# A change to a kernel

A Trainium2 kernel in raw Bass. Each change is traced through the code before it is run; then its result is given, and at the end why.

## The inputs

From the reference program:

~~~python
D_MODEL = 1024
BATCH = 1
SEQ = 256
DEPTH = 1
CHUNK = 64
RWKV_HEAD_DIM = 64
RWKV_WIDTH = D_MODEL
RWKV_HEADS = RWKV_WIDTH // RWKV_HEAD_DIM
CONV_WIDTH = D_MODEL
CONV_KERNEL = 31
DECAY_LORA = D_MODEL // 16
A_LORA = D_MODEL // 16
V_LORA = D_MODEL // 32
G_LORA = D_MODEL // 8
D_FF = -(-8 * D_MODEL // (3 * 256)) * 256
N_IN_COLS = 3 * RWKV_WIDTH + 2 * CONV_WIDTH + 2 * D_MODEL
RMS_EPS = 1e-6
LN_EPS = 1e-5
GN_EPS = 64e-5
DEPTH_2 = 2
N_MIXERS = 2
N_SSD = (DEPTH_2 + 1) // 2
N_FOX = DEPTH_2 // 2
EPS = 1e-6
SSD_EXPAND = 2
SSD_D_INNER = SSD_EXPAND * D_MODEL
SSD_HEAD_DIM = 64
SSD_HEADS = SSD_D_INNER // SSD_HEAD_DIM
SSD_GROUPS = 4
SSD_HPG = SSD_HEADS // SSD_GROUPS
SSD_STATE = 128
SSD_CONV = 4
SSD_CHUNK = 128
SSD_CONV_DIM = SSD_D_INNER + 2 * SSD_GROUPS * SSD_STATE
SSD_IN_DIM = SSD_D_INNER + SSD_CONV_DIM + SSD_HEADS
FOX_HEAD_DIM = 64
FOX_HEADS = D_MODEL // FOX_HEAD_DIM
FOX_D = FOX_HEADS * FOX_HEAD_DIM
FOX_IN_DIM = 4 * FOX_D + FOX_HEADS
def setup_inputs(seed=0):
    out = dict(first_inputs(seed))
    for name, value in second_inputs(seed + 1).items():
        if name != "x":
            out[name + "_2"] = value
    return out
def setup_inputs(seed=0):
    import zlib
    import numpy as np
    out = dict(_drawn_inputs(seed))
    spreads = {}
    factors = {'decay_w1': 4.08,
     'decay_w2': 4.126,
     'k_k': 2.744,
     'gn_b': 8.0,
     'conv_b': 4.208,
     'conv_ln_b': 8.0,
     'mix_norm_g_2': 6.533,
     'ffn_norm_g_2': 8.0,
     'ssd_conv_b_2': 7.052,
     'ssd_d_2': 145.309,
     'ssd_norm_g_2': 8.0,
     'fox_b_f_2': 12.407,
     'fox_q_norm_g_2': 88.845,
     'fox_k_norm_g_2': 34.262,
     'ffn_conv_b_2': 8.0,
     'final_norm_g_2': 22.673}
    for name, (base, spread) in spreads.items():
        noise = np.random.default_rng([zlib.crc32(name.encode()), seed]).standard_normal(out[name].shape)
        drawn = base * np.exp(spread * noise) if base else spread * noise
        out[name] = __import__('jax').numpy.asarray(drawn.astype(out[name].dtype))
    for name, factor in factors.items():
        out[name] = (out[name] * factor).astype(out[name].dtype)
    return out
~~~

## The kernel

This version passes the check below. Parts that the changes do not touch are left out, as marked.

~~~python
import itertools
from contextlib import ExitStack
import concourse.bass as bass
from concourse import mybir
F32 = mybir.dt.float32
F32R = mybir.dt.float32r
ALU = mybir.AluOpType
ACT = mybir.ActivationFunctionType
AX_X = mybir.AxisListType.X
P = 128
T = 256
D = 1024
KC = D // P
# ... lines 14 to 20 left out
RWKV_HEADS, HEAD = 16, 64
CHUNK = 32
NCHUNK = T // CHUNK
CONV_TAPS, PE_PAIRS = 31, 2
# ... lines 25 to 51 left out
def build(nc, a, out):
    ctx = ExitStack()
    with ctx:
        sems = {}
        def sem(name):
            if name not in sems:
                sems[name] = ctx.enter_context(nc.semaphore(name))
            return sems[name]
# ... lines 60 to 72 left out
        ident = sb("ident", [P, P])
# ... lines 74 to 84 left out
        bonus = small[0:RWKV_HEADS, :]
# ... lines 86 to 98 left out
        def slot(i):
            return pj[:, 8 * i:8 * i + 8, :]
        R, K, V, U, GATE, BK, KK, A, TMP, W, G = 0, 1, 2, 3, 4, 5, 7, 8, 9, 10, 11
        ZR, ZC, OUT1 = K, A, R
        SQ = GATE
        mix_tmp, rate_tmp = slot(BK), slot(BK + 1)
        unmixed = [slot(BK), slot(BK + 1), sub[:, 0:8, :]]
        y_hi = nc.alloc_sbuf_tensor_at("y_hi", [P, KC, T], F32R, offset=arena_base + 8 * BK * T * 4)
        y_lo = nc.alloc_sbuf_tensor_at("y_lo", [P, KC, T], F32R, offset=arena_base + 8 * (BK + 1) * T * 4)
        PE_TILES, NDIAG, DIAG_LEAD = 2 * PE_PAIRS, 24, 8
        diag = [slot(ZC)[:, i // 4, HEAD * (i % 4):HEAD * (i % 4) + HEAD] for i in range(NDIAG)]
        Z_EARLY, Z_CHUNK = 2, (2, 2, 2, 2, 1, 1, 1, 3)
# ... lines 111 to 118 stand in the diff
        w2 = pj[:, 8 * V:8 * V + 12, :].rearrange("p a b -> p (a b)")
        LORA = 8
        lora_w, lora_a, lora_g = sub[0:64, LORA, :], sub[64:128, LORA, :], sub[:, LORA + 1, :]
        bk = pj[:, 40:56, :].rearrange("p a b -> p (a b)").rearrange("p (k c j s) -> p k c j s", k=KC, c=NCHUNK, j=2)
        region = pj[:, 72:88, :].rearrange("p a b -> p (a b)")
        lab_t = region[:, 0:RWKV_HEADS * T // 4]
        side = [slice(64 * q, 64 * q + 64) for q in range(2)]
        quarter = [slice(CHUNK * r, CHUNK * r + CHUNK) for r in range(4)]
        g_buf = [region[side[q], 0:1024].rearrange("p (h n) -> p h n", h=RWKV_HEADS) for q in range(2)]
        uv = [region[side[q], 1024:2048] for q in range(2)]
        inverse = region[:, 2048:3072].rearrange("p (c m h t) -> p c m h t", c=NCHUNK, m=2, h=2)
# ... lines 130 to 133 left out
        mt = flat_sub[:, 1024:2048].rearrange("p (s t) -> p s t", t=CHUNK)
# ... lines 135 to 180 left out
        NS, FOX_UNITS, O_GROUP = 4, 16, 4
# ... lines 182 to 185 left out
        def fox_unit(i):
            q, r = divmod(i, O_GROUP)
            first = 2 * O_GROUP * (q // 2) + 4 * (r // 2) + r % 2
            return q % 2, (first, first + 2), 2 * O_GROUP * q + first % (2 * O_GROUP)
# ... lines 190 to 196 left out
        pb = [ctx.enter_context(nc.psum_tensor(f"pb{i}", [P, 512], F32)) for i in range(8)]
        def u_rows(c, r):
            v = uv[c % 2][CHUNK:2 * CHUNK, :].rearrange("p (m r h v) -> p r m h v", m=2, r=4, h=2)
            return v[:, r].rearrange("p m h v -> p m (h v)")
        def u_out(r):
# ... lines 202 to 207 stand in the diff
        def cols(ap, first):
            v = ap.rearrange("(k p) n -> p k n", p=P)
            return lambda u: [(c, v[:, :, bass.ds(first + UNIT_COLS * u + c.start, HALF)]) for c in halves]
# ... lines 211 to 230 left out
        L = {}
# ... lines 232 to 288 left out
                body(u, u % 2, u == n - 1)
        def nth(ly, u, p, table):
            return table[u] if isinstance(u, int) else table[p] + (u - p) * ((table[p + 2] - table[p]) // 2)
# ... lines 292 to 298 stand in the diff
            def body(u, p, last):
                part = u % ly.k_split if isinstance(u, int) else 0
                k0, nk = (ly.first_k(u), ly.nkc[u]) if isinstance(u, int) else (0, KC)
                first, final = part == 0, part == ly.k_split - 1
# ... lines 303 to 374 left out
        def raw_piece(ly, u, s, nk, m):
            if ly.name == "ug" and u % PE_PAIRS == 0:
                pair = raw[s][:, 0:nk, 2 * P * (m // 2):2 * P * (m // 2) + 2 * P]
# ... lines 378 to 381 left out
        def act_head(act, ly, u, p, m):
            s = (ly.u0 + p) % 2
            nk = ly.nkc[u] if isinstance(u, int) else KC
            if m % (M_PER_UNIT // 2) == 0:
                half = m // (M_PER_UNIT // 2)
                act.wait_ge(sem(f"landed{s}{half}"), nth(ly, u, p, ly.landed[half]))
            if ly.name == "lora_in" and m == 2:
                act.wait_ge(sem("lora_steps"), 5)
            act.wait_ge(sem("block_done"), ly.item0 + M_PER_UNIT * u + m + 1)
            act.activation(piece(ly, u, w_hi[m], nk, m), raw_piece(ly, u, s, nk, m), ACT.Copy).then_inc(sem("w_hi_ready"), 1)
        def dve_rest(dve, ly, u, p, m):
            s = (ly.u0 + p) % 2
            nk = ly.nkc[u] if isinstance(u, int) else KC
            dve.wait_ge(sem("w_hi_ready"), ly.item0 + M_PER_UNIT * u + m + 1)
            dve.tensor_tensor(piece(ly, u, w_lo[m], nk, m), raw_piece(ly, u, s, nk, m), piece(ly, u, w_hi[m], nk, m).bitcast(F32),
                              ALU.subtract).then_inc(sem("w_lo_ready"), 1)
# ... lines 398 to 476 left out
        def load_params(eng, tiles, signal, share=slice(None)):
            for t, p0, m, c, src in list(param_pieces(tiles))[share]:
                eng.dma_start(par_tok[p0:p0 + m, t, c], src).then_inc(sem(signal), 16)
# ... lines 480 to 486 left out
        def _(sp):
            sp.dma_start(x_tok, a["x"][0].rearrange("(c p) d -> p c d", p=P)).then_inc(sem("x_loaded"), 16)
            load_params(sp, range(1), "par_first", slice(0, PAR_SHARE))
            for ly in order:
                s0 = ly.u0 % 2
                def body(u, p, last):
                    s = (ly.u0 + p) % 2
                    nk = ly.nkc[u] if isinstance(u, int) else KC
                    for half in range(2):
# ... lines 496 to 502 left out
                        for c, src in parts:
                            dst = raw[s][:, c, :] if ly.by_k else raw[s][:, 0:nk, c]
                            sp.dma_start(dst, src).then_inc(sem(f"landed{s}{half}"), 16)
# ... lines 506 to 511 left out
                if ly.name == "down2":
                    sp.dma_start(gain_last, a["final_norm_g_2"].rearrange("(a d) -> a d", a=1).broadcast_to([P, D])).then_inc(sem("small_loaded"), 16)
                if ly.name == "conv_out":
# ... lines 515 to 517 left out
                    for h in range(2):
                        for i, name in enumerate(("fox_q_norm_g_2", "fox_k_norm_g_2")):
                            sp.dma_start(fox_g[64 * h:64 * h + 64, i:i + 1], a[name][0].rearrange("(d a) -> d a", a=1)).then_inc(sem("small_loaded"), 16)
                        sp.dma_start(d_rows[64 * h:64 * h + 64, :], a["ssd_d_2"][0].rearrange("(a h) -> a h", a=1).broadcast_to([64, SSD_HEADS])).then_inc(sem("small_loaded"), 16)
# ... lines 522 to 537 left out
        def _(pool):
# ... lines 539 to 564 left out
            for b in range(4):
                rows = slice(32 * b, 32 * b + 32)
                link(pool.tensor_copy(g_mask[rows, 0:CHUNK], tri[rows, rows]))
                link(pool.tensor_tensor(g_mask[rows, CHUNK:2 * CHUNK], tri[rows, rows], ident[rows, rows], ALU.subtract))
# ... lines 569 to 574 left out
                add(i, i + 2)
            add(0, 4)
            pool.tensor_tensor(sub[:, 0, :], sub[:, 0, :], sub[:, 1, :], ALU.add).then_inc(sem("sq_added"), 1)
# ... lines 578 to 583 stand in the diff
                pool.dma_start(lt[quarter[r]], sub_in[quarter[r]].rearrange("s (y t) -> y s t", t=CHUNK)).then_inc(sem("sub_dma"), 16)
# ... lines 585 to 590 stand in the diff
                        pool.wait_ge(sem("glu_silu_raw"), FC * n + 2 * u + m + 1)
                        pool.tensor_tensor(s_tile[m], s_tile[m], rstd[:, :], ALU.mult).then_inc(sem("glu_silu"), 1)
                units(pool, ly, body)
            silu_tiles(L["up0"], 0)
            ACS_OUT = 96
            def decay_piece(i):
                c, hq = divmod(i, 8)
                src = acs_dram[c].rearrange("(a h) l -> a (h l)", a=1)[:, 4 * P * hq:4 * P * hq + 4 * P]
                if i >= 2:
                    pool.wait_ge(sem(f"decay_landed{i % 2}"), 16 * (i // 2))
                pool.dma_start(att[i % NATT].rearrange("p h l -> p (h l)"), src.broadcast_to([P, 4 * P])).then_inc(sem(f"decay_landed{i % 2}"), 16)
# ... lines 602 to 609 left out
            for h in range(2):
                src = acs_dram[2].rearrange("(a m t) l -> t a m l", a=1, t=2)[h]
                pool.dma_start(eab[64 * h:64 * h + 64, :, :], src.broadcast_to([64, SSD_Z, P])).then_inc(sem("sub_dma"), 16)
# ... lines 613 to 620 left out
            pool.dma_start(key_bias[1].rearrange("p h k -> p (h k)"), flat.broadcast_to([P, FOX_HEADS * T])).then_inc(sem("sub_dma"), 16)
# ... lines 622 to 628 left out
        def _(act):
# ... lines 630 to 634 left out
            def high(n, k):
                name, o = NORMS[n]
                act.wait_ge(sem("x_ready"), KC * n + k + 1)
                act.activation(x_hi[:, k, :], x_res[:, k, :], ACT.Copy, scale=par_col(name, o + k)).then_inc(sem("x_hi_ready"), 1)
# ... lines 639 to 659 left out
            def mix_keep(i, tiles):
                for k in tiles:
                    first = L["rk"].evac0 + KC * i if i < 2 else L["v"].evac0
                    act.wait_ge(sem("evac_done"), first + k + 1 + BANKS)
# ... lines 664 to 693 left out
            def lora_gate_evac():
                for j in range(4):
                    act.wait_ge(sem("lora2_done"), 4 + j + 1)
                    act.activation(slot(G)[:, 2 * j:2 * j + 2, :], pb[4 + j][:, :], ACT.Copy).then_inc(sem("lora_ready"), 1)
            def keys(tiles):
                for k in tiles:
                    act.activation(slot(KK)[:, k, :], slot(K)[:, k, :], ACT.Copy, scale=par_col("k_k", k)).then_inc(sem("mix_kept"), 1)
            def v_stages(u, m):
# ... lines 702 to 723 left out
                if i == 5:
                    act.wait_ge(sem("cum_ready"), KC)
                    act.activation(slot(W), slot(TMP), ACT.Exp, scale=-EXP_MINUS_HALF).then_inc(sem("decay_ready"), 1)
                    act.wait_ge(sem("decay_ready"), 1)
                    act.activation(slot(TMP), slot(TMP), ACT.Exp, scale=EXP_MINUS_HALF).then_inc(sem("decay_ready"), 1)
                if i == 7:
                    act.wait_ge(sem("bonus_done"), 1)
                    act.activation(bonus, pb[4][0:RWKV_HEADS, 0:T], ACT.Copy).then_inc(sem("bonus_ready"), 1)
# ... lines 732 to 742 left out
            act.activation(slot(GATE), slot(GATE), ACT.Sigmoid).then_inc(sem("gate_ready"), 1)
            def v_rows(c):
                act.wait_ge(sem("v_turned"), c // 4 + 1)
                if c >= 2:
                    act.wait_ge(sem("y2_done"), c - 1)
                go(act.activation(uv[c % 2][0:CHUNK, 0:512], pb[2][quarter[c % 4], :], ACT.Copy))
                act.activation(uv[c % 2][0:CHUNK, 512:1024], pb[3][quarter[c % 4], :], ACT.Copy).then_inc(sem("v_rows"), 1)
            def bk_rows(c):
# ... lines 751 to 754 left out
                act.activation(bk_t[c % 2][:, 512:1024], pb[1][0:64, :], ACT.Copy).then_inc(sem("bk_rows"), 1)
            def scale_keys(c):
                if c:
                    act.wait_ge(sem("bk_turned"), c)
                for k in range(KC):
                    ins = act.activation(keys_scaled[:, k, :], bk[:, k, c, :, :].rearrange("p j s -> p (j s)"), ACT.Copy,
                                         scale=chunk_decay[:, k, c:c + 1])
                    if k < KC - 1:
                        go(ins)
                ins.then_inc(sem("bk_scaled"), 1)
            def tap_weights(q, first, last):
                for s in range(first, last):
                    for c in range(2):
                        n = 2 * (CONV_TAPS * q + s) + c
                        if n >= NDIAG and c == 0:
                            act.wait_ge(sem("tap_summed"), (n - NDIAG) // 2 + 1)
                        act.activation(diag[n % NDIAG], ident2[:, :], ACT.Copy,
                                       scale=par_col("conv_dw_pe", 2 * (CONV_TAPS * q + CONV_TAPS - 1 - s) + c)).then_inc(sem("tap_ready"), 1)
# ... lines 773 to 791 stand in the diff
            scale_keys(1)
# ... lines 793 to 803 stand in the diff
                act.activation(x_buf[:, 1], pb[5][:, 0:P].rearrange("p (m v) -> p m v", m=2), ACT.Copy).then_inc(sem("x_rows_a"), 1)
                if c + 2 < NCHUNK:
                    bk_rows(c + 1)
                if c + 3 < NCHUNK:
                    scale_keys(c + 2)
                for j in range(BANKS + Z_FIRST[c], min(BANKS + Z_FIRST[c + 1], len(L["z"]) * M_PER_UNIT)):
                    z_head(j)
                if c == LN_SUM:
                    act.wait_ge(sem("evac_done"), L["z"].evac0 + BANKS + KC)
                    act.activation(slot(ZR), slot(ZR), ACT.Sigmoid).then_inc(sem("z_ready"), 1)
                if c == LN_VAR:
                    log_exp()
                    act.wait_ge(sem("ln_centred"), 2)
                    act.activation(slot(U), slot(GATE), ACT.Square).then_inc(sem("ln_act"), 1)
                if c == LN_SCALE:
                    act_head(act, L["conv_out"], 0, 0, 0)
                    act.wait_ge(sem("g_done"), NCHUNK)
                    for k in range(KC):
                        if k % 4 == 0:
                            act.wait_ge(sem("ln_ready"), k // 4 + 1)
                        act.activation(slot(GATE)[:, k, :], slot(GATE)[:, k, :], ACT.Silu, scale=par_col("conv_ln_w", k),
                                       bias=par_col("conv_ln_b", k)).then_inc(sem("ln_act"), 1)
# ... lines 826 to 836 stand in the diff
                    act.wait_ge(sem("ln_var"), 1)
                    link(act.activation(rs[:, :], pb[5][:, 0:T], ACT.Ln, bias=eps[:, 1:2], scale=1.0 / D))
                    act.activation(rs[:, :], rs[:, :], ACT.Exp, scale=-0.5).then_inc(sem("ln_act"), 1)
# ... lines 840 to 845 stand in the diff
                return slot(i)[:, 2 * b:2 * b + 2, :].rearrange("p k t -> p (k t)")
            log_exp()
# ... lines 848 to 854 stand in the diff
                        act.activation(slot(U)[:, k, :], slot(G)[:, k, :], ACT.Copy, scale=par_col("gn_w", k)).then_inc(sem("gn_act"), 1)
                if (u, m) == (0, 2):
                    act.wait_ge(sem("gn_var"), 1)
                    for b in range(4):
                        link(act.activation(pair(TMP, b), pb[4 + b][:, :], ACT.Ln, bias=eps[:, 2:3], scale=1.0 / HEAD))
                        act.activation(pair(TMP, b), pair(TMP, b), ACT.Exp, scale=-0.5).then_inc(sem("gn_root"), 1)
                if (u, m) in ((0, 3), (1, 0)):
                    for b in range(2 * u, 2 * u + 2):
                        act.wait_ge(sem("mix_in"), b + 1)
                        for k in (2 * b, 2 * b + 1):
                            act.activation(x_hi[:, k, :], slot(R)[:, k, :], ACT.Copy).then_inc(sem("x_hi_ready"), 1)
            act_layer(act, L["conv_out"], gn_stages, nxt=L["rwkv_out"])
            def mixed_head(j):
                act.wait_ge(sem("mix_in"), 4 + j + 1)
                act.activation(y_hi[:, j, :], slot(ZC)[:, j, :], ACT.Copy).then_inc(sem("x_hi_ready"), 1)
# ... lines 870 to 874 left out
            def branch_squares(i, first, tiles):
                for k in tiles:
                    act.wait_ge(sem("evac_done"), first + k + 1 + BANKS)
# ... lines 878 to 892 left out
            def ffn(n, up, down, nxt=None, down_hook=None):
                src = g_tile if n == 0 else c_tile
                def sig(u, m):
# ... lines 896 to 899 left out
                    act.activation(s_tile[m], src[m], ACT.Silu).then_inc(sem("glu_silu_raw"), 1)
                def head(u, m):
# ... lines 902 to 904 left out
                    act.activation(o, a_tile[m], ACT.Copy).then_inc(sem("act_hi_ready"), 1)
# ... lines 906 to 916 left out
            def residual_rows():
                for i in range(4):
                    act.wait_ge(sem("x_turned"), 4 + i + 1)
                    act.activation(x_last[:, i // 2, UNIT_COLS * (i % 2):UNIT_COLS * (i % 2) + UNIT_COLS], pb[4 + i][:, :], ACT.Copy).then_inc(sem("res_ready"), 1)
# ... lines 921 to 933 left out
            def down0_hook(u, m):
                first = L["down0"].evac0
# ... lines 936 to 994 left out
            def yz_heads(g):
                for m in range(4 * g, 4 * g + 4):
                    act.wait_ge(sem("yn_ready"), m + 1)
                    act.activation(yz_hi[:, m, :], y_ssd[:, m, :], ACT.Copy).then_inc(sem("yz_hi_ready"), 1)
# ... lines 999 to 1070 left out
            def o_head(k):
                act.wait_ge(sem("o_ready"), 2 * (k // O_GROUP + 1))
                act.activation(o_hi[:, k, :], o_fox[:, k, :], ACT.Copy).then_inc(sem("x_hi_ready"), 1)
# ... lines 1074 to 1082 left out
            for i in range(FOX_UNITS + 2):
# ... lines 1084 to 1095 left out
                if i >= 2:
# ... lines 1097 to 1101 left out
                    act.activation(pt[s][:, 0:n], pb[2 + j % 2][:, 0:n], ACT.Copy).then_inc(sem("pt_ready"), 1)
# ... lines 1103 to 1113 left out
            for c in range(2):
# ... lines 1115 to 1124 left out
                act.activation(y, y, ACT.Copy, scale=stat_last[:, 3, c:c + 1]).then_inc(sem("y_tok_ready1"), 1)
        @block.vector
        def _(dve):
# ... lines 1128 to 1206 left out
            def prep(i):
# ... lines 1208 to 1217 left out
                if i == 4:
# ... lines 1219 to 1224 left out
                    dve.nop().then_inc(sem("dve_stages"), 1)
# ... lines 1226 to 1236 left out
                if i == 7:
# ... lines 1238 to 1240 left out
                    dve.nop().then_inc(sem("dve_stages"), 1)
                if i == 8:
                    go(tt(bk_v[:, :, 0, :], chunks(K), chunks(TMP), ALU.mult))
                if i == 9:
                    go(tt(slot(R), slot(R), slot(W), ALU.mult))
                    sync()
                    dve.nop().then_inc(sem("dve_stages"), 1)
# ... lines 1248 to 1302 left out
            def z_evac(first, last):
                for j in range(first, min(last, len(L["z"]) * M_PER_UNIT)):
                    dve.wait_ge(sem("block_done"), L["z"].item0 + j + 1 + BANKS)
                    if j == KC:
                        dve.wait_ge(sem("tap_summed"), CONV_TAPS * PE_PAIRS)
                    o = slot(ZR)[:, j, :] if j < KC else slot(ZC)[:, j - KC, :]
                    tt(o, z_bank(j), rstd[:, :], ALU.mult).then_inc(sem("evac_done"), 1)
# ... lines 1310 to 1316 left out
            dve.nop().then_inc(sem("dve_stages"), 1)
# ... lines 1318 to 1321 left out
            dve.nop().then_inc(sem("dve_stages"), 1)
# ... lines 1323 to 1340 left out
                dve.nop().then_inc(sem("g_masked"), 1)
# ... lines 1342 to 1349 left out
            def mix_rest(i, tiles, src, hi, lo):
                for k in tiles:
                    dve.wait_ge(sem("x_hi_ready"), KC * (i + 1) + k + 1)
                    tt(lo[:, k, :], slot(src)[:, k, :], hi[:, k, :].bitcast(F32), ALU.subtract).then_inc(sem("x_lo_ready"), 1)
            def pair(i, b):
                return slot(i)[:, 2 * b:2 * b + 2, :].rearrange("p k t -> p (k t)")
            cv = slot(GATE)
            for c in range(NCHUNK):
                if c == LN_SCALE:
                    dve.wait_ge(sem("ln_act"), 2)
                    for h in range(2):
                        tt(cv[:, 4 * h:4 * h + 4, :], cv[:, 4 * h:4 * h + 4, :], rs[:, :].unsqueeze(1).broadcast_to([P, 4, T]),
                           ALU.mult).then_inc(sem("ln_ready"), 1)
                for i in range(max(Z_CHUNK[c], Z_CHUNK[c - 1] if c else 0)):
                    if i < Z_CHUNK[c]:
# ... lines 1365 to 1383 stand in the diff
                    mask_products(c + 1)
                    state_sum(c)
# ... lines 1386 to 1388 left out
                if c == LN_SUM:
# ... lines 1390 to 1392 left out
                    tt(cv, cv, rs[:, :].unsqueeze(1).broadcast_to([P, KC, T]), ALU.subtract).then_inc(sem("ln_centred"), 1)
            dve.wait_ge(sem("gn_mean"), 1)
            dve.wait_ge(sem("y_out"), NCHUNK)
            for b in range(4):
                stt(pair(R, b), pb[4 + b][:, :], -1.0 / HEAD, pair(R, b), ALU.mult, ALU.add).then_inc(sem("gn_dve"), 1)
            def gate_conv(u, m):
                o = slot(ZC)[:, M_PER_UNIT * u + m, :]
# ... lines 1400 to 1410 stand in the diff
                        go(tt(pair(R, b), pair(R, b), pair(U, b), ALU.mult))
                if (u, m) == (0, 2):
                    sync()
                    for b in range(4):
                        dve.wait_ge(sem("gn_root"), b + 1)
                        link(tt(pair(R, b), pair(R, b), pair(TMP, b), ALU.mult))
                        tt(pair(R, b), pair(R, b), pair(W, b), ALU.add).then_inc(sem("mix_in"), 1)
                if (u, m) in ((1, 0), (1, 1)):
                    mix_rest(1, range(4 * m, 4 * m + 4), R, x_hi, x_lo)
            dve.wait_ge(sem("z_ready"), 2)
            dve_layer(dve, L["conv_out"], gate_conv, gn_steps, nxt=L["rwkv_out"])
# ... lines 1422 to 1435 left out
            def branch_out(i, src):
                def out_block(u, m):
                    j = M_PER_UNIT * u + m
                    dve.tensor_copy(tile(src, j), pb[m][:, 0:T]).then_inc(sem("evac_done"), 1)
                    if j == KC - 1:
                        dve.wait_ge(sem("evac_done"), L["down0" if i else "w_out"].evac1 + BANKS)
                        tt(sub[:, j, :], tile(src, j), tile(src, j), ALU.mult).then_inc(sem("osq_last"), 1)
                return out_block
            def post_norm(i, n, src, name, nxt):
# ... lines 1445 to 1449 left out
                def add(k):
                    dve.wait_ge(sem("dve_chain"), done + k + 1)
                    tt(x_res[:, k, :], x_res[:, k, :], tile(src, k), ALU.add).then_inc(sem("x_ready"), 1)
# ... lines 1453 to 1537 left out
            def xbc_taps(u, first):
                for s in range(1, SSD_TAPS):
                    for i in range(2):
# ... lines 1541 to 1545 left out
                        else:
                            dve.wait_ge(sem("xbc_step"), 8 * u + 2 * first + 2 * (s - 2) + i + 1)
# ... lines 1548 to 1570 left out
            def heads_x(c, b):
                i = 4 * c + b
                dve.wait_ge(sem("xs_turned"), i + 1)
                tt(xdt[:, c, 512 * b:512 * b + 512].rearrange("p (h d) -> p h d", d=HEAD),
                   pb[i % 2][:, :].rearrange("p (h d) -> p h d", d=HEAD),
                   tok_heads[:, 2 + c, 8 * b:8 * b + 8].unsqueeze(2).broadcast_to([P, 8, HEAD]), ALU.mult).then_inc(sem("xdt_ready"), 1)
                if c == 0:
                    dve.wait_ge(sem("xdt_ready"), b + 1)
                    tt(xdt_end[:, 512 * b:512 * b + 512].rearrange("p (h d) -> p h d", d=HEAD),
                       xdt[:, 0, 512 * b:512 * b + 512].rearrange("p (h d) -> p h d", d=HEAD),
                       tok_heads[:, 4, 8 * b:8 * b + 8].unsqueeze(2).broadcast_to([P, 8, HEAD]), ALU.mult).then_inc(sem("xdt_end_ready"), 1)
            heads_x(0, 0)
            for c in range(2):
                dve.wait_ge(sem("cb_done"), c + 1)
                tt(cbm[:, c], pb[6 + c][:, :].rearrange("p (g l) -> p g l", l=P),
                   tri[:, :].unsqueeze(1).broadcast_to([P, SSD_GROUPS, P]), ALU.mult).then_inc(sem("cbm_ready"), 1)
# ... lines 1587 to 1601 left out
            for i in range(17):
# ... lines 1603 to 1610 left out
                if i < 16:
# ... lines 1612 to 1614 left out
                    tt(t, t, cbm[:, c, hq // 2, :].unsqueeze(1).broadcast_to([P, 4, P]), ALU.mult).then_inc(sem("att_ready"), 1)
                if i >= 1:
                    c, hq = divmod(i - 1, 8)
                    dve.wait_ge(sem("y_done"), i)
                    src = pb[2 + (i - 1) % 2][:, 0:T].rearrange("p (m l) -> p m l", l=P)
# ... lines 1620 to 1688 left out
            def v_rows(half):
                for c in range(2):
                    dve.wait_ge(sem("v_fox_turned"), 2 * half + c + 1)
                    dve.tensor_copy(v_tok[:, c, 512 * half:512 * half + 512], pb[6 + c][:, :]).then_inc(sem("v_fox_ready"), 1)
# ... lines 1693 to 1705 left out
            def o_scale(q):
# ... lines 1707 to 1712 left out
                tt(o_tok[q % 2].rearrange("p (h d) -> p h d", d=HEAD), pb[4 + 3 * (q % 2)][:, :].rearrange("p (h d) -> p h d", d=HEAD),
                   fox_stat[:, 2, r].unsqueeze(2).broadcast_to([P, 2 * O_GROUP, HEAD]), ALU.mult).then_inc(sem("o_scaled"), 1)
# ... lines 1715 to 1789 left out
        def _(pe):
# ... lines 1791 to 1835 left out
            def lora_pairs(first):
                for j in (first, first + 1):
                    if j >= 2:
                        pe.wait_ge(sem("lora_ready"), 2 * j - 2)
                    for m in (2 * j, 2 * j + 1):
                        for f in range(2):
                            rows, src, _ = lora_rows[f]
# ... lines 1843 to 1845 left out
            def lora_gates():
                rows, src, mid = lora_rows[2]
# ... lines 1848 to 1854 left out
            def v_products(u, m):
# ... lines 1856 to 1867 left out
                if i == 6:
                    pe.wait_ge(sem("dve_stages"), BONUS_MADE)
# ... lines 1870 to 1873 left out
            def lower_products(u, m):
                part = M_PER_UNIT * u + m - LAB_BLOCK
                if part not in (0, 1):
                    return
                if part == 0:
                    pe.wait_ge(sem("dve_stages"), PAIRS_MADE)
                    pe.wait_ge(sem("bonus_ready"), 1)
                for y in range(4 * KC):
                    k, c = y // 4, 4 * part + y % 4
                    for h in range(2):
                        ins = mm(pb[4 + 2 * h][quarter[c % 4], T * part + CHUNK * k:T * part + CHUNK * k + CHUNK], bk[side[h], k, c, 1, :],
# ... lines 1885 to 1894 stand in the diff
                    for k in range(KC):
                        mm(z_bank(j), w_hi[m][:, k, :], x_hi[:, k, :], start=k == 0, stop=False)
                        mm(z_bank(j), w_hi[m][:, k, :], x_lo[:, k, :], start=False, stop=False)
                        ins = mm(z_bank(j), w_lo[m][:, k, :], x_hi[:, k, :], start=False, stop=k == KC - 1)
                    ins.then_inc(sem("block_done"), 1)
            def z_out(last):
                pe.wait_ge(sem("evac_done"), L["z"].evac0 + BANKS + min(last, len(L["z"]) * M_PER_UNIT))
            def x_out(h):
                i, r = h // 8, h // 2 % 4
                return pb[4 + h % 2][quarter[r], 64 * i:64 * i + 64]
            def chunk_products(c):
                if c == 0:
                    pe.wait_ge(sem("dve_stages"), R_DECAYED)
                if c % 4 == 0 and c:
                    pe.wait_ge(sem("v_rows"), c)
# ... lines 1910 to 1927 left out
            z_blocks(0, Z_EARLY)
            pe.wait_ge(sem("evac_done"), L["ug"].evac1 + BANKS)
            chunk_products(0)
            pe.wait_ge(sem("dve_stages"), GLU_MADE)
            for q in range(PE_PAIRS):
                if q == 1:
                    z_out(Z_EARLY)
                for s in range(CONV_TAPS):
                    i = CONV_TAPS * q + s
# ... lines 1937 to 1943 stand in the diff
            chunk_keys(0)
            pe.wait_ge(sem("dve_stages"), INVERSES_MADE)
            for i in range(CHUNK // INV_GROUP):
# ... lines 1947 to 1955 stand in the diff
                pe.wait_ge(sem("v_rows"), c + 1)
                pe.wait_ge(sem("g_masked"), c + 1)
# ... lines 1958 to 1960 left out
                if c == LN_SUM + 1:
                    pe.wait_ge(sem("ln_centred"), 1)
                if c == LN_VAR + 1:
                    pe.wait_ge(sem("ln_act"), 2)
                for h in range(RWKV_HEADS):
                    m = h // 2
                    mm(x_out(h), g_buf[q][0:CHUNK, h, CHUNK:2 * CHUNK], uv[q][0:CHUNK, 64 * h:64 * h + 64], start=m < 4, stop=False, skip_group_check=True)
                pe.wait_ge(sem("state_ready"), c + 1)
                for h in range(RWKV_HEADS):
                    m, rows = h // 2, side[h % 2]
                    ins = mm(x_out(h), slot(KK)[rows, m, t], state[rows, m, :], start=False, stop=m >= 4, skip_group_check=True)
# ... lines 1972 to 1993 stand in the diff
                             x_buf[quarter[r], h % 2, i, :], start=True, stop=True)
# ... lines 1995 to 2000 stand in the diff
                if c == LN_VAR:
                    pe.wait_ge(sem("ln_act"), 1)
                    feature_sums(pb[5][:, 0:T], slot(U)).then_inc(sem("ln_var"), 1)
                pe.wait_ge(sem("u_rows_v"), c + 1)
                pe.wait_ge(sem("u_rows_a"), c + 1)
                if c + 1 < NCHUNK:
                    pe.wait_ge(sem("bk_rows"), c + 1)
                    z_out(Z_FIRST[c + 1])
                    for h in range(RWKV_HEADS):
# ... lines 2010 to 2012 left out
                for h in range(RWKV_HEADS):
                    ins = mm(pb[7][64 * (h % 2):64 * (h % 2) + 64, CHUNK * (h // 2):CHUNK * (h // 2) + CHUNK],
                             uv[q][:, 64 * h:64 * h + 64], g_buf[q][:, h, 0:CHUNK], start=False, stop=h >= 14, skip_group_check=True)
                ins.then_inc(sem("y2_done"), 1)
            z_out(len(L["z"]) * M_PER_UNIT)
            pe.wait_ge(sem("y_out"), NCHUNK)
            head_sums(slot(R), 4).then_inc(sem("gn_mean"), 1)
            def group_sums(u, m):
# ... lines 2021 to 2027 stand in the diff
            def post_squares(i):
                pe.wait_ge(sem("sq_acc"), ACC_BRANCH[i])
# ... lines 2030 to 2261 left out
~~~

## The check

Each version is built for the chip and then run in the instruction-level simulator with its race detector on. The run must end, and the outputs must be finite and agree with the reference within bounds. A version can fail by a data race, a semaphore race, a deadlock, NaN or inf, wrong values, a read of memory that it has not written, or a refusal by the build. The simulator fills memory that was never written with NaN and refuses most reads of bytes that still belong to an earlier tile.

## Change 1, to the kernel above

~~~diff
--- before.py
+++ after.py
@@ -111,8 +111,10 @@
         Z_FIRST = list(itertools.accumulate(Z_CHUNK, initial=Z_EARLY))
         DVE_TAPS = (3, 4, 4, 4, 4)
         DVE_EARLY = CONV_TAPS - sum(DVE_TAPS)
+        PAIR_BANKS = ((4, 7), (5, 6))
+        INV_BANKS = PAIR_BANKS[0]
         LN_SUM, LN_VAR, LN_SCALE = len(DVE_TAPS), len(DVE_TAPS) + 1, len(DVE_TAPS) + 2
-        LAB_BLOCK, SUB_BLOCK, SUB_STEPS = 2, 7, (3, 3, 2, 1, 1, 1, 1, 1, 1)
+        LAB_BLOCK, SUB_BLOCK, SUB_STEPS = 2, 8, (3, 3, 2, 2, 1, 1, 1, 1)
         x_tok = pj[:, 40:48, :].rearrange("p a b -> p (a b)").rearrange("p (c d) -> p c d", c=2)
         par_tok = pj[:, 48:52, :].rearrange("p a b -> p (a b)")[:, 0:par_tiles * P].rearrange("p (t c) -> p t c", c=P)
         tmp2 = sub[:, 0:8, :]
@@ -202,6 +204,7 @@
             return pb[4][quarter[r], 0:T].rearrange("p (m n) -> p m n", m=2)
         acs_dram = nc.dram_tensor("acs_dram", [3, SSD_HEADS, P], F32, kind="Internal").ap()
         sub_in = nc.dram_tensor("sub_in", [P, RWKV_HEADS * T // 4], F32, kind="Internal").ap()
+        bonus_dram = nc.dram_tensor("bonus_dram", [RWKV_HEADS, T], F32, kind="Internal").ap()
         cum_dram = nc.dram_tensor("cum_dram", [FOX_HEADS, T], F32, kind="Internal").ap()
         HALF = UNIT_COLS // 2
         halves = (slice(0, HALF), slice(HALF, UNIT_COLS))
@@ -292,7 +295,7 @@
         BANKS = M_PER_UNIT
         INV_GROUP = 512 // 32
         def z_bank(j):
-            return pb[7 - j % 2][:, T:2 * T]
+            return pb[6 - j % 2][:, T:2 * T]
         BONUS_MADE, PAIRS_MADE, R_DECAYED, GLU_MADE, INVERSES_MADE = 1, 2, 3, 4, 5
         STATE_ZEROED = 1
         def pe_layer(pe, ly, hi, lo, in_ready, in_base, hook=None, after_two=None, halfway=None, spread=None, before_last=None):
@@ -578,6 +581,7 @@
             pool.wait_ge(sem("lab_ready"), 2)
             pool.wait_ge(sem("bonus_ready"), 1)
             pool.dma_start(sub_in, lab_t).then_inc(sem("sub_dma"), 16)
+            pool.dma_start(bonus_dram, bonus).then_inc(sem("bonus_out"), 16)
             pool.wait_ge(sem("sub_dma"), 16)
             pool.wait_ge(sem("mixed"), 3 * KC)
             for r in range(4):
@@ -585,6 +589,11 @@
             pool.wait_ge(sem("dve_stages"), INVERSES_MADE)
             link(pool.memset(state, 0.0))
             pool.nop().then_inc(sem("pool_stages"), 1)
+            pool.wait_ge(sem("bonus_out"), 16)
+            pool.wait_ge(sem("ln_act"), 2)
+            for h in range(2):
+                src = bonus_dram.rearrange("(a m h) t -> h a m t", a=1, h=2)[h]
+                pool.dma_start(slot(U)[side[h]], src.broadcast_to([64, KC, T])).then_inc(sem("bonus_out"), 16)
             def silu_tiles(ly, n):
                 def body(u, p, last):
                     for m in range(2):
@@ -773,19 +782,21 @@
             def conv_pair(q):
                 act.wait_ge(sem("tap_summed"), CONV_TAPS * (q + 1))
                 for a in range(2):
-                    act.activation(slot(GATE)[:, 2 * q + a, :], pb[4 + 2 * q + a][:, 0:T], ACT.Identity,
+                    act.activation(slot(GATE)[:, 2 * q + a, :], pb[PAIR_BANKS[q][a]][:, 0:T], ACT.Identity,
                                    bias=par_col("conv_b", 2 * q + a)).then_inc(sem("conv_ready"), 1)
             act.wait_ge(sem("dve_stages"), PAIRS_MADE)
             tap_weights(0, 0, NDIAG // 2)
+            act.wait_ge(sem("dve_stages"), R_DECAYED)
+            scale_keys(0)
             act.wait_ge(sem("dve_stages"), GLU_MADE)
             for j in range(BANKS, BANKS + Z_EARLY):
                 z_head(j)
+            v_rows(0)
             tap_weights(0, NDIAG // 2, CONV_TAPS)
             for q in range(1, PE_PAIRS):
                 tap_weights(q, 0, DIAG_LEAD)
                 conv_pair(q - 1)
                 tap_weights(q, DIAG_LEAD, CONV_TAPS)
-            scale_keys(0)
             conv_pair(PE_PAIRS - 1)
             act.wait_ge(sem("dve_stages"), INVERSES_MADE)
             bk_rows(0)
@@ -793,11 +804,10 @@
             for i in range(CHUNK // INV_GROUP):
                 act.wait_ge(sem("inverse_turned"), i + 1)
                 act.activation(inverse[:, :, :, :, INV_GROUP * i:INV_GROUP * (i + 1)].rearrange("p c m h t -> p (c m h) t"),
-                               pb[4 + i][:, :].rearrange("p (t y) -> p y t", y=32), ACT.Copy).then_inc(sem("inverse_rows"), 1)
+                               pb[INV_BANKS[i]][:, :].rearrange("p (t y) -> p y t", y=32), ACT.Copy).then_inc(sem("inverse_rows"), 1)
             def conv_head(k):
                 act.wait_ge(sem("ln_act"), 2 + k + 1)
                 act.activation(y_hi[:, k, :], slot(GATE)[:, k, :], ACT.Copy).then_inc(sem("x_hi_ready"), 1)
-            v_rows(0)
             for c in range(NCHUNK):
                 act.wait_ge(sem("x_done"), c + 1)
                 go(act.activation(x_buf[:, 0], pb[4][:, 0:P].rearrange("p (m v) -> p m v", m=2), ACT.Copy))
@@ -826,11 +836,11 @@
                         if k:
                             conv_head(k - 1)
                     conv_head(KC - 1)
-                    for m in (1, 2):
-                        act_head(act, L["conv_out"], 0, 0, m)
                 act.wait_ge(sem("u_done"), c + 1)
                 go(act.activation(u_rows(c, 2), u_out(2), ACT.Copy))
                 act.activation(u_rows(c, 3), u_out(3), ACT.Copy).then_inc(sem("u_rows_a"), 1)
+                if c == LN_SCALE:
+                    act_head(act, L["conv_out"], 0, 0, 1)
                 if c + 1 < NCHUNK:
                     v_rows(c + 1)
                 if c == LN_VAR:
@@ -840,6 +850,7 @@
                 act.wait_ge(sem("y2_done"), c + 1)
                 act.activation(slot(R)[:, :, CHUNK * c:CHUNK * c + CHUNK],
                                pb[7][:, 0:T].rearrange("p (m t) -> p m t", t=CHUNK), ACT.Copy).then_inc(sem("y_out"), 1)
+            act_head(act, L["conv_out"], 0, 0, 2)
             act.wait_ge(sem("evac_done"), L["z"].evac1 + BANKS)
             act.activation(slot(ZC), slot(ZC), ACT.Sigmoid).then_inc(sem("z_ready"), 1)
             def pair(i, b):
@@ -848,7 +859,7 @@
             def gn_stages(u, m):
                 if (u, m) == (0, 0):
                     for b in range(4):
-                        act.wait_ge(sem("gn_dve"), 4 + b + 1)
+                        act.wait_ge(sem("gn_dve"), 1 + b + 1)
                         act.activation(tmp2[:, 2 * b:2 * b + 2, :].rearrange("p k t -> p (k t)"), pair(R, b), ACT.Square).then_inc(sem("gn_act"), 1)
                 if (u, m) == (0, 1):
                     for k in range(KC):
@@ -1365,19 +1376,21 @@
                         z_evac(Z_FIRST[c] + i, Z_FIRST[c] + i + 1)
                     if c and i < Z_CHUNK[c - 1]:
                         z_rests(BANKS + Z_FIRST[c - 1] + i, BANKS + Z_FIRST[c - 1] + i + 1)
-                    if c + 1 == NCHUNK:
-                        if i == 1:
-                            mix_rest(0, range(KC // 2), GATE, y_hi, y_lo)
-                        if i == 2:
-                            mix_rest(0, range(KC // 2, KC), GATE, y_hi, y_lo)
-                        dve_rest(dve, L["conv_out"], 0, 0, i)
+                    if c + 1 == NCHUNK and i == 0:
+                        dve_rest(dve, L["conv_out"], 0, 0, 0)
+                    if c + 1 == NCHUNK and i == 1:
+                        mix_rest(0, range(KC // 2), GATE, y_hi, y_lo)
+                        break
                 dve.wait_ge(sem("u_done"), c + 1)
                 go(dve.tensor_copy(u_rows(c, 0), u_out(0)))
                 dve.tensor_copy(u_rows(c, 1), u_out(1)).then_inc(sem("u_rows_v"), 1)
                 if c + 1 == NCHUNK:
-                    dve.wait_ge(sem("bonus_out"), 1)
-                    for b in range(4):
-                        tt(pair(W, b), pair(V, b), pb[b][:, :], ALU.mult).then_inc(sem("gn_dve"), 1)
+                    mix_rest(0, range(KC // 2, KC), GATE, y_hi, y_lo)
+                    z_evac(Z_FIRST[c] + 2, Z_FIRST[c + 1])
+                    for m in (1, 2):
+                        dve_rest(dve, L["conv_out"], 0, 0, m)
+                    dve.wait_ge(sem("bonus_out"), 48)
+                    tt(slot(W), slot(V), slot(U), ALU.mult).then_inc(sem("gn_dve"), 1)
                 if c + 1 < NCHUNK:
                     dve.wait_ge(sem("y1_done"), c + 1)
                     go(tt(state, state, chunk_decay[:, :, c:c + 1].broadcast_to([P, KC, 64]), ALU.mult))
@@ -1400,11 +1413,11 @@
                 tt(o, o, pb[m][:, 0:T], ALU.mult).then_inc(sem("evac_done"), 1)
             def gn_steps(u, m):
                 if (u, m) == (0, 0):
-                    dve.wait_ge(sem("gn_dve"), 4)
+                    dve.wait_ge(sem("gn_dve"), 1)
                     for k in range(KC):
                         go(stt(slot(W)[:, k, :], slot(W)[:, k, :], par_col("gn_b", k), slot(G)[:, k, :], ALU.add, ALU.mult))
                 if (u, m) == (0, 1):
-                    dve.wait_ge(sem("gn_dve"), 4 + 4)
+                    dve.wait_ge(sem("gn_dve"), 1 + 4)
                     dve.wait_ge(sem("gn_act"), 4)
                     dve.wait_ge(sem("gn_act"), 4 + KC)
                     for b in range(4):
@@ -1885,10 +1898,12 @@
                                  slot(KK)[side[h], k, CHUNK * c:CHUNK * c + CHUNK], start=True, stop=True)
                 ins.then_inc(sem("lab_done"), 1)
             pe_layer(pe, L["ug"], x_hi, x_lo, "x_lo_ready", X_BASE[0], lower_products)
-            def z_blocks(first, last):
+            def z_blocks(first, last, c=None):
                 ly = L["z"]
                 for j in range(first, min(last, len(ly) * M_PER_UNIT)):
                     m = j % M_PER_UNIT
+                    if j % 2 and c is not None:
+                        pe.wait_ge(sem("x_rows_a"), c + 1)
                     pe.wait_ge(sem("w_lo_ready"), ly.item0 + j + 1)
                     if j >= 2:
                         pe.wait_ge(sem("evac_done"), ly.evac0 + BANKS + j - 1)
@@ -1937,7 +1952,7 @@
                     pe.wait_ge(sem("tap_ready"), 2 * i + 2)
                     for c in range(2):
                         for a in range(2):
-                            ins = mm(pb[4 + 2 * q + a][side[c], s:T], diag[(2 * i + c) % NDIAG][side[a], :],
+                            ins = mm(pb[PAIR_BANKS[q][a]][side[c], s:T], diag[(2 * i + c) % NDIAG][side[a], :],
                                      slot(U)[side[a], 2 * q + c, 0:T - s], start=s == 0, stop=s == CONV_TAPS - 1, skip_group_check=True)
                     ins.then_inc(sem("tap_summed"), 1)
             pe.wait_ge(sem("conv_ready"), 2)
@@ -1947,9 +1962,8 @@
                 for j in range(INV_GROUP):
                     for r in range(4):
                         pick = ident[:, :].rearrange("p (y r h) -> p r y h", r=4, h=2)[:, r]
-                        ins = mm(pb[4 + i][quarter[r], 32 * j:32 * j + 32], mt[:, :, INV_GROUP * i + j], pick, start=True, stop=True)
+                        ins = mm(pb[INV_BANKS[i]][quarter[r], 32 * j:32 * j + 32], mt[:, :, INV_GROUP * i + j], pick, start=True, stop=True)
                 ins.then_inc(sem("inverse_turned"), 1)
-            pe.wait_ge(sem("inverse_rows"), CHUNK // INV_GROUP)
             pe.wait_ge(sem("conv_ready"), PE_TILES)
             for c in range(NCHUNK):
                 t, q = slice(CHUNK * c, CHUNK * c + CHUNK), c % 2
@@ -1972,22 +1986,20 @@
                 ins.then_inc(sem("x_done"), 1)
                 if c + 2 < NCHUNK:
                     chunk_keys(c + 1)
+                if c + 1 < NCHUNK:
+                    z_blocks(Z_FIRST[c], Z_FIRST[c + 1], c)
                 if c:
                     pe.wait_ge(sem("y_out"), c)
-                z_blocks(Z_FIRST[c], Z_FIRST[c + 1])
-                z_out((Z_FIRST[c + 1] - 1) // 2 * 2 + 1)
                 for h in range(RWKV_HEADS):
                     m, rows = h // 2, side[h % 2]
                     ins = mm(pb[7][rows, CHUNK * m:CHUNK * m + CHUNK], state[rows, m, :], slot(R)[rows, m, t],
                              start=m == 0, stop=False, skip_group_check=True)
                 ins.then_inc(sem("y1_done"), 1)
                 if c + 1 == NCHUNK:
-                    for h in range(RWKV_HEADS):
-                        m = h // 2
-                        ins = mm(pb[m // 2][64 * (h % 2):64 * (h % 2) + 64, T * (m % 2):T * (m % 2) + T],
-                                 ident[0:RWKV_HEADS, h:h + 1].broadcast_to([RWKV_HEADS, 64]), bonus, start=True, stop=True)
-                    ins.then_inc(sem("bonus_out"), 1)
+                    z_blocks(Z_FIRST[c], Z_FIRST[c] + 2, c)
                 pe.wait_ge(sem("x_rows_a"), c + 1)
+                if c == 0:
+                    pe.wait_ge(sem("inverse_rows"), CHUNK // INV_GROUP)
                 for h in range(RWKV_HEADS):
                     i, r = h // 8, h // 2 % 4
                     ins = mm(pb[4][quarter[r], P * i + 64 * (h % 2):P * i + 64 * (h % 2) + 64], inverse[quarter[r], 2 * (c % 4) + c // 4, i, h % 2, :],
@@ -1995,6 +2007,10 @@
                 ins.then_inc(sem("u_done"), 1)
                 if c + 1 < NCHUNK:
                     chunk_products(c + 1)
+                else:
+                    z_blocks(Z_FIRST[c] + 2, Z_FIRST[c + 1], c)
+                if c in (LN_SUM, LN_VAR):
+                    z_out(Z_FIRST[c + 1])
                 if c == LN_SUM:
                     pe.wait_ge(sem("conv_ready"), PE_TILES + 1)
                     feature_sums(pb[5][:, 0:T], slot(GATE)).then_inc(sem("ln_mean"), 1)
@@ -2021,7 +2037,6 @@
                 if (u, m) == (0, 1):
                     pe.wait_ge(sem("gn_act"), 4)
                     head_sums(tmp2, 4).then_inc(sem("gn_var"), 1)
-            pe.wait_ge(sem("gn_dve"), 4)
             pe_layer(pe, L["conv_out"], y_hi, y_lo, "x_lo_ready", KC, group_sums)
             pe_layer(pe, L["rwkv_out"], x_hi, x_lo, "x_lo_ready", 2 * KC)
             pe_layer(pe, L["w_out"], y_hi, y_lo, "x_lo_ready", 3 * KC)
~~~

### Trace

1. The hunks, in diff order.
- Constants: `PAIR_BANKS = ((4, 7), (5, 6))`, `INV_BANKS` = (4, 7); `SUB_BLOCK` 7→8, with eight `SUB_STEPS` instead of nine.
- New DRAM tensor `bonus_dram` [16, 256].
- `z_bank`: pb7/pb6 becomes pb6/pb5, columns 256:512.
- Pool: stores `bonus`, then two broadcast loads into `slot(U)`; semaphore `bonus_out`, waits on `ln_act`.
- ACT: conv evacuation banks change, `scale_keys(0)` and `v_rows(0)` move earlier, the inverse is copied from `INV_BANKS`, conv_out heads 1 and 2 move later, and the `gn_dve` bases become 1.
- DVE: the chunk 7 order changes, and the bonus product reads `slot(U)`.
- PE: `z_blocks` gains an `x_rows_a` wait, conv and inverse banks change, the `inverse_rows` wait moves into chunk 0, z blocks move, the bonus matmuls go, `z_out` is added at chunks 5 and 6, and one `gn_dve` wait goes.

2. Step tables. The old `SUB_STEPS` sum to 14 and the new ones 3+3+2+2+1+1+1+1 = 14. Starting one block later with one entry fewer ends at the same block. The readers of these constants are left out; the counts agree.

3. Early z and conv banks. `Z_FIRST` is [2,4,6,8,10,11,12,13,16]. Early blocks 0 and 1 land in pb6 and pb5. Pair q=0 then writes pb4 and pb7, which is disjoint. Pair q=1 writes pb5 and pb6; could it overtake the evacuation of z? `if q == 1: z_out(Z_EARLY)` waits for both evacuations, so no.

4. The inverse transposes write pb4 (i=0) and pb7 (i=1). Both held conv pair 0. PE waits `conv_ready` 2 first, and ACT has read both tiles by then. That write is ordered.

5. Who reads those inverse banks, and what is the next write to them? ACT does `act.wait_ge(sem("inverse_turned"), i + 1)` and copies all 512 columns of `pb[INV_BANKS[i]]` in all 128 partitions, incrementing `inverse_rows`. For i=0 this reads pb4.
PE previously held at `pe.wait_ge(sem("inverse_rows"), CHUNK // INV_GROUP)` (value 2) before the chunk loop. That line is deleted. At c=0 PE now waits `conv_ready` 4, `v_rows` 1 and `g_masked` 1, then issues `mm(x_out(h), ...)`. With h=0, `x_out` is `pb[4 + 0][quarter[0], 0:64]`; even heads together cover pb4 columns 0:128 in all four quadrants. The moved wait, `if c == 0: pe.wait_ge(sem("inverse_rows"), ...)`, stands only before the u products, after every x product.

6. Does another wait order ACT's read of pb4 before that write? `conv_ready` 4 comes from `conv_pair(PE_PAIRS - 1)`, earlier on ACT than the inverse copies. `v_rows` 1 used to be incremented after those copies, which would have ordered them; the change moves `v_rows(0)` to before `tap_weights(0, NDIAG // 2, CONV_TAPS)`, so it now says nothing about them. `g_masked` 1 comes from DVE: a nop after the masking, with no printed dependency on `inverse_rows`. `state_ready` 1 is waited only after the first set of x products, and concerns the state. Lines 1958 to 1960 are left out, directly before the x products; nothing printed suggests that they repeat a wait which stood a few lines above them.
So PE may write pb4 while ACT is still reading it. The second transpose group, 64 small matmuls into pb7, gives the copy time on many schedules, but ACT need not have started. The Trainium skill's PSUM page says to guard by bank and quadrant, and that a TensorE write against a ScalarE read there raises a collision. Here even the bytes overlap, columns 0:128. pb7 carries no such hazard: its next write is the y1 product, with a `start=True` write at m=0. Is that ordered after ACT's pb7 copy?

7. At c=0 `if c:` skips the `y_out` wait. Before y1, `z_blocks(2, 4, 0)` runs, and j=3 waits `x_rows_a` 1. ACT increments that after both inverse copies in its queue, and ScalarE is FIFO. So y1's write to pb7 is ordered, as are the u products; only the x products are exposed. pb5, the odd-head half of x, was last read by `conv_pair(1)`, covered by `conv_ready` 4.

8. z blocks in pb5. ACT reads x rows from pb5 columns 0:128 while odd z blocks write columns 256:512 of the same bank. The added `pe.wait_ge(sem("x_rows_a"), c + 1)` for odd j closes it. Feature sums in pb5 at chunks 5 and 6 follow `z_out(Z_FIRST[c + 1])`. The next chunk's x products follow the kept `z_out(Z_FIRST[c + 1])` ahead of the state products. The banks used by `chunk_products` are left out, so whether it meets an unevacuated odd z block in pb5 stays undecided.

9. Progress at chunk 7. PE runs blocks 13 and 14, u, then 15. Block 13 needs `x_rows_a` 8, which ACT gives before its conv heads. Block 14 needs z evacuation through j=12, done in chunk 6. Block 15 needs j=13, evacuated by DVE at i=0. DVE's `mix_rest` for tiles 0..3 needs conv heads, which ACT issues before its `u_done` wait. `act_head` m=1 needs z block 13, m=2 needs block 14. No cycle appears.

10. Bonus path. The store raises `bonus_out` to 16 and Pool waits 16 before the reads; both loads bring 48, and DVE waits 48. Head 2m+h maps to `slot(U)[side[h], m]`, the same mapping as the deleted matmuls. `slot(U)` was last read by the `ln_var` sums, and `ln_act` 2 follows `ln_var`. DVE writes `slot(W)`, which overlaps `inverse`, only after `u_done` 8. The counts 1 and 1+4 match one bonus increment and four further ones. ACT's later rewrite of `slot(U)` follows `gn_dve` 5.

11. `scale_keys(0)` reads `bk` and `chunk_decay` after `R_DECAYED`; the placement of `keys_scaled` and the writer of `chunk_decay` are left out. `v_rows(0)` waits `v_turned` 1 from `chunk_products(0)`, which PE reaches before any tap, so no cycle with ACT.

12. Weighing. The deletion in step 5 together with the move of `v_rows(0)` leaves the chunk 0 x products in pb4 unordered against ACT's copy of the inverse out of pb4. It is met at the first chunk, before any value could be compared. The race detector should report it whatever the simulated timing, unless unseen lines order it. The rest looks sound. The forecast is a data race on pb4.

Verdict before the run: it fails with a data race (chance of passing: 14 in 100).

### Result

The version failed with a data race.

~~~text
PsumBankConflict: PSUM bank conflict (core 0): PE WRITE(pb4) and the earlier Activation READ(pb4) both use PSUM bank 4, partitions 0-31, and nothing orders them: the earlier instruction is Activation instruction #299 and engine PE is only synchronized with Activation instructions through #288.
Prior Instruction I-1362 : ACT Activation wait:S[inverse_turned]>=1 out=[dt.float32@pj_set+20480:[[24576, 128], [32, 32], [1, 16]]] in=[dt.float32@pb4_set:[[512, 128], [1, 32], [32, 16]], 0, 1, 0] func=ActivationFunctionType.Copy  update:S[inverse_rows]++1
Current Instruction I-8919 :  PE Matmult wait:S[g_masked]>=1 out=[dt.float32@pb4_set:[[512, 32], [1, 64]]] in=[dt.float32@pj_set+19456:[[24576, 32], [1, 64]], dt.float32@pj_set+18464:[[24576, 32], [1, 32]]] start_tensor_calc=True stop_tensor_calc=False tile_size=(32, 32) tile_position=(0, 0) 
~~~

## Trying a fix

Steps 5 and 6 found this. Activation #299 (I-1362) is the `i=0` inverse copy, reading pb4 after `inverse_turned` 1; PE's I-8919 is the first chunk 0 x product, and its `g_masked` wait reaches Activation only through #288. One `inverse_rows` increment is missing before it.

~~~diff
--- before.py
+++ after.py
@@ -1966,4 +1966,5 @@
                 ins.then_inc(sem("inverse_turned"), 1)
             pe.wait_ge(sem("conv_ready"), PE_TILES)
+            pe.wait_ge(sem("inverse_rows"), 1)
             for c in range(NCHUNK):
                 t, q = slice(CHUNK * c, CHUNK * c + CHUNK), c % 2
~~~

Count 1 is the completion of the copy out of pb4, so every x product now follows it. The second increment comes later on the same engine, and the kept wait for 2 still guards the u products' reads. y1 in pb7 follows `x_rows_a` 1. ACT's copy needs only the transposes that PE has already issued, so no cycle arises. The risk left is a hidden fault: banks in `chunk_products`, or the place of `keys_scaled`, both in left-out lines. Chance of passing: 76 in 100.

The patched version passed the check.

The pass confirms that one increment closes the race; the patched version was not run on a chip. It cures the fault and keeps the overlap with the pb7 copy. It gives up the overlap of the x products with the pb4 copy; a wait under `c == 0` just before their loop would also do.

Two phrases need correcting. "its `g_masked` wait reaches Activation only through #288": the message says this of "engine PE", not of that wait. "needs only the transposes": `scale_keys(1)`, ahead of the copy on ACT, also waits `bk_turned` 1, likely from `chunk_keys(0)`, which PE issues earlier.

## Why change 1 failed

The rule that decides the case is that two engines on one PSUM bank and quadrant must be ordered. It comes from the Trainium skill's PSUM page and from the check. Before the change, the wait for both copies ahead of the chunk loop ordered this pair, and so did `v_rows(0)` by its later place in ACT's queue. By that page an actual overlap on a chip raises `PSUM_COLLISION` and can corrupt the read.

The trace in hindsight. The forecast was right. Step 5 decided it, and step 6 ruled out `v_rows`, `conv_ready` and `g_masked` as substitutes; both hold.

Step 6 rested on left-out lines 1958 to 1960 and on the left-out masking ahead of the `g_masked` nop; the message confirms that nothing there orders the pair. Step 8 left `chunk_products` against odd z blocks in pb5 open, and step 11 left the placement of `keys_scaled` and the writer of `chunk_decay` open. The patched version keeps all of those lines, so the check finds no fault in them. Steps 9 and 10 closed chunk 7 and the bonus path, whose lines also stand unchanged.

Step 7 closed pb7 by `x_rows_a`. The patched version waits for only one inverse copy before the x products, so the pb7 copy is still ordered later, as that step describes, and the pass bears it out. No second fault showed.

To carry over. When a wait is moved past matmuls, or a copy on the other engine is moved earlier in its queue, list every PSUM bank and quadrant that the copies left behind still read and find, for each, a wait before the next matmul that writes there. A semaphore that used to cover those copies only by its place in the queue no longer covers them once the increment that is waited for comes before them.
